# A change to a kernel

A Trainium2 kernel in Tile for eight cores. Each change is traced through the code before it is run; then its result is given, and at the end why.

## The inputs

From the reference program:

~~~python
D_MODEL = 2048
BATCH = 1
SEQ = 256
DEPTH = 1
MIX_WIDTH = D_MODEL
POOL_WIDTH = MIX_WIDTH // 2
POOL_WINDOWS = (2, 4, 8, 16)
POOL_GROUP = POOL_WIDTH // len(POOL_WINDOWS)
ATTN_WIDTH = MIX_WIDTH - POOL_WIDTH
HEAD_DIM = 128
N_HEADS = ATTN_WIDTH // HEAD_DIM
DILATED_PATTERNS = ((128, 1), (512, 4), (2048, 16))
MAX_WINDOW = max(w for w, _ in DILATED_PATTERNS)
Q_BLOCK = 128
IN_WIDTH = POOL_WIDTH + 3 * ATTN_WIDTH
D_FF = 4 * D_MODEL
NORM_EPS = 1e-6
kernel_name = "hybrid_pool_dilated_attn_block"
_drawn_inputs = setup_float32
def setup_float32(seed: int = 0) -> dict:
    key = jax.random.key(0)
    ks = jax.random.split(key, 12)
    f32 = jnp.float32
    x = jax.random.normal(ks[0], (BATCH, SEQ, D_MODEL), f32)
    norm_mix_g = 1.0 + 0.05 * jax.random.normal(ks[1], (DEPTH, D_MODEL), f32)
    w_in = jax.random.normal(ks[2], (DEPTH, D_MODEL, IN_WIDTH), f32) * D_MODEL ** -0.5
    pool_w = jax.random.normal(ks[3], (DEPTH, len(POOL_WINDOWS), POOL_GROUP, POOL_GROUP), f32) * POOL_GROUP ** -0.5
    pool_scale = 1.0 + 0.1 * jax.random.normal(ks[4], (DEPTH, POOL_WIDTH), f32)
    pool_out_norm_g = 1.0 + 0.05 * jax.random.normal(ks[5], (DEPTH, POOL_WIDTH), f32)
    attn_out_norm_g = 1.0 + 0.05 * jax.random.normal(ks[6], (DEPTH, ATTN_WIDTH), f32)
    w_out = jax.random.normal(ks[7], (DEPTH, MIX_WIDTH, D_MODEL), f32) * MIX_WIDTH ** -0.5
    norm_mlp_g = 1.0 + 0.05 * jax.random.normal(ks[8], (DEPTH, D_MODEL), f32)
    w_up = jax.random.normal(ks[9], (DEPTH, D_MODEL, D_FF), f32) * D_MODEL ** -0.5
    w_down = jax.random.normal(ks[10], (DEPTH, D_FF, D_MODEL), f32) * D_FF ** -0.5
    norm_final_g = 1.0 + 0.05 * jax.random.normal(ks[11], (D_MODEL,), f32)
    return {"x": x, "norm_mix_g": norm_mix_g, "w_in": w_in, "pool_w": pool_w,
            "pool_scale": pool_scale, "pool_out_norm_g": pool_out_norm_g,
            "attn_out_norm_g": attn_out_norm_g, "w_out": w_out, "norm_mlp_g": norm_mlp_g,
            "w_up": w_up, "w_down": w_down, "norm_final_g": norm_final_g}
def setup_float32(seed=0):
    import zlib
    import numpy as np
    out = dict(_drawn_inputs(seed))
    spreads = {}
    factors = {}
    for name, (base, spread) in spreads.items():
        noise = np.random.default_rng([zlib.crc32(name.encode()), seed]).standard_normal(out[name].shape)
        drawn = base * np.exp(spread * noise) if base else spread * noise
        out[name] = __import__('jax').numpy.asarray(drawn.astype(out[name].dtype))
    for name, factor in factors.items():
        out[name] = (out[name] * factor).astype(out[name].dtype)
    return out
def setup_inputs():
    return {k: jnp.asarray(v).astype(jnp.bfloat16) for k, v in setup_float32(0).items()}
~~~

## The kernel

This version passes the check below.

~~~python
import ml_dtypes
import numpy as np
import concourse.bass as bass
from concourse import mybir
from concourse.libnrt import CoreAddress, get_dma_mask_from_physical, logical_to_physical_core_id
G8 = [list(range(8))]
BF = mybir.dt.bfloat16
F32 = mybir.dt.float32
ALU = mybir.AluOpType
ACT = mybir.ActivationFunctionType
AX = mybir.AxisListType
EPS = 1e-6
NEG = -1.0e30
PARTNERS = (4, 5, 6, 7, 1, 2, 3, 0)
def input_shard_spec():
    X = ("core_a", "core_b", "hbm")
    H = ("hbm", "core_a", "core_b")
    return {
        "x": (None, None, "hbm"),
        "norm_mix_g": (None, "hbm"),
        "w_in": (None, "hbm", None),
        "pool_w": (None, ("core_a", "core_b"), None, "hbm"),
        "pool_scale": (None, X),
        "pool_out_norm_g": (None, X),
        "attn_out_norm_g": (None, X),
        "w_out": (None, None, H),
        "norm_mlp_g": (None, H),
        "w_up": (None, None, X),
        "w_down": (None, X, None),
        "norm_final_g": (H,),
    }
def col_block(rank):
    return 4 * (rank % 2) + rank // 2
def rank_of_block(cb):
    return 2 * (cb % 4) + cb // 4
def attention_bias():
    p = np.arange(128)[:, None]
    j = np.arange(256)[None, :]
    d = 128 + p - j
    cnt = (d <= 128).astype(np.float64) + (d % 4 == 0) + (d % 16 == 0)
    cnt = np.where(d >= 0, cnt, 0)
    ln = np.where(cnt > 0, np.log(np.maximum(cnt, 1)), NEG)
    sl = 2.0 ** -np.arange(1, 9)
    return (ln[None] - sl[:, None, None] * d[None]).astype(np.float32)
def pool_operators():
    res = np.zeros((4, 128, 384))
    s = np.arange(128)[:, None]
    for g, w in enumerate((2, 4, 8, 16)):
        t = np.arange(256)[None, :]
        e = t - s
        res[g, :, 0:256] = ((e >= 0) & (e < w)) / np.minimum(t + 1, w) - (e == 0)
        e = e[:, 0:128]
        res[g, :, 256:384] = ((e >= 0) & (e < w)) / w - (e == 0)
    return res.astype(np.float32)
def kernel(tc, ins, outs):
    nc = tc.nc
    out = outs[0]
    V, S, P, T = nc.vector, nc.scalar, nc.gpsimd, nc.tensor
    c_bias = nc.inline_tensor(attention_bias().reshape(1024, 256))
    c_pool = nc.inline_tensor(pool_operators().reshape(512, 384).astype(ml_dtypes.bfloat16))
    c_idb = nc.inline_tensor(np.eye(128, dtype=np.float32).astype(ml_dtypes.bfloat16))
    steps = []
    def at(t, f):
        steps.append((t, len(steps), f))
    def run():
        for _, _, f in sorted(steps, key=lambda e: e[:2]):
            f()
        steps.clear()
    with tc.sbuf_pool(name="c", bufs=1) as cp, tc.sbuf_pool(name="w", bufs=1) as wp, tc.sbuf_pool(
        name="t", bufs=3
    ) as tp, tc.psum_pool(name="ps", bufs=8) as pp:
        pid_s = nc.sync.partition_id()
        pid_v = nc.vector.partition_id()
        def psum():
            return pp.tile([128, 512], F32, name="ps", tag="ps")
        def psum_b():
            return pp.tile([128, 1024], BF, name="psb", tag="ps")
        chain = []
        def load(dst, src, depth=3):
            i = nc.sync.dma_start(out=dst, in_=src)
            if depth and len(chain) >= depth:
                tc.add_manual_dep(
                    i.ins,
                    chain[-depth].ins.name,
                    mybir.DependencyInfo(mybir.DependencyClass.Sync, mybir.DependencyReason.DATA),
                    reason="pace the weight stream",
                )
            chain.append(i)
        x_sb = cp.tile([128, 2, 1024], BF, name="x_sb")
        idb = cp.tile([128, 128], BF, name="idb")
        gmv = cp.tile([8, 128], BF, name="gmv")
        vec = cp.tile([5, 128], BF, name="vec")
        nc.scalar.dma_start(out=gmv[:], in_=ins["norm_mix_g"][0].rearrange("(k p) -> k p", p=128))
        nc.sync.dma_start(out=idb[:], in_=c_idb[:, :])
        for b in range(2):
            nc.sync.dma_start(out=x_sb[:, b], in_=ins["x"][0, b * 128 : b * 128 + 128, :])
        w_in = ins["w_in"][0].rearrange("(k p) c -> p k c", p=128)
        wi = {}
        for n, off in (("q", 1024), ("k", 2048), ("v", 3072), ("u", 0)):
            for c in range(2):
                wi[n, c] = wp.tile([128, 4, 256], BF, name=f"wi_{n}{c}")
                load(wi[n, c][:], w_in[:, 4 * c : 4 * c + 4, bass.ds((pid_s // 2) * 256 + off, 256)], depth=4)
        for lo, n, key in ((0, 2, "norm_mlp_g"), (2, 1, "pool_scale"), (3, 1, "pool_out_norm_g"), (4, 1, "attn_out_norm_g")):
            nc.sync.dma_start(out=vec[lo : lo + n, :], in_=ins[key][0].rearrange("(k p) -> k p", p=128))
        bias = cp.tile([128, 256], F32, name="bias")
        load(bias[:], c_bias[bass.ds(pid_s * 128, 128), :])
        at_ = cp.tile([128, 384], BF, name="at")
        load(at_[:], c_pool[bass.ds((pid_s // 2) * 128, 128), :])
        pw = cp.tile([128, 2, 128], BF, name="pw")
        load(pw[:], ins["pool_w"][0, 0].rearrange("(p k) f -> p k f", k=2))
        w_o = ins["w_out"][0].rearrange("(k p) c -> p k c", p=128)
        wo = []
        for i in range(8):
            wo.append(wp.tile([128, 2, 256], BF, name=f"wo{i}"))
            load(wo[i][:], w_o[:, 2 * i : 2 * i + 2], depth=4)
        w_up = ins["w_up"][0].rearrange("(k p) c -> p k c", p=128)
        wu = {}
        for c in range(4):
            n = 2 if c < 2 else 4
            for i in range(16 // n):
                w = wp.tile([128, n, 256], BF, name=f"wu{c}_{i}")
                load(w[:], w_up[:, n * i : n * i + n, 256 * c : 256 * c + 256], depth=4)
                for k in range(n):
                    wu[c, n * i + k] = w[:, k]
        g3 = cp.tile([128, 256], BF, name="g3")
        load(g3[:], ins["norm_final_g"][:].unsqueeze(0).to_broadcast([128, 256]))
        w_dn = ins["w_down"][0].rearrange("(k p) c -> p k c", p=128)
        wd = {}
        bits = [pid_s % 2, (pid_s // 2) % 2, pid_s // 4]
        for j, m in enumerate(PARTNERS):
            flip = [(1 - bits[i]) if m >> i & 1 else bits[i] for i in range(3)]
            for i in range(2):
                wd[j, i] = wp.tile([128, 4, 256], BF, name=f"wd{j}_{i}")
                load(wd[j, i][:], w_dn[:, 4 * i : 4 * i + 4, bass.ds(flip[0] * 1024 + flip[1] * 256 + flip[2] * 512, 256)], depth=4)
        ssx = cp.tile([128, 2], F32, name="ssx")
        ssx_r = cp.tile([128, 2], F32, name="ssx_r")
        st = [cp.tile([128, 2, 3, 128], BF, name=f"st{b}") for b in range(2)]
        st_r = [cp.tile([128, 3, 128], BF, name=f"st_r{b}") for b in range(2)]
        us = [cp.tile([128, 256], BF, name=f"us{b}") for b in range(2)]
        us_r = [cp.tile([128, 256], BF, name=f"us_r{b}") for b in range(2)]
        yA = [cp.tile([128, 128], BF, name=f"yA{b}") for b in range(2)]
        yP = [cp.tile([128, 128], BF, name=f"yP{b}") for b in range(2)]
        yA_all = [cp.tile([128, 8, 128], BF, name=f"yAa{b}") for b in range(2)]
        yP_all = [cp.tile([128, 8, 128], BF, name=f"yPa{b}") for b in range(2)]
        ssy = [cp.tile([128, 2], F32, name=f"ssy{b}") for b in range(2)]
        ssy_all = [cp.tile([128, 8, 2], F32, name=f"ssya{b}") for b in range(2)]
        x1T = [[cp.tile([128, 128], BF, name=f"x1T{b}{c}") for c in range(2)] for b in range(2)]
        x1T_all = [[cp.tile([128, 8, 128], BF, name=f"x1Ta{b}{c}") for c in range(2)] for b in range(2)]
        ss2 = [cp.tile([128, 1], F32, name=f"ss2{b}") for b in range(2)]
        ss2_all = [cp.tile([128, 8, 1], F32, name=f"ss2a{b}") for b in range(2)]
        prt_in = {(b, j): cp.tile([128, 256], BF, name=f"prti{b}_{j}") for b in range(2) for j in range(7)}
        fin = [cp.tile([128, 256], BF, name=f"fin{b}") for b in range(2)]
        fin_all = [cp.tile([128, 8, 256], BF, name=f"fina{b}") for b in range(2)]
        ss3 = [cp.tile([128, 1], F32, name=f"ss3{b}") for b in range(2)]
        ss3_all = [cp.tile([128, 8, 1], F32, name=f"ss3a{b}") for b in range(2)]
        warm = cp.tile([128, 512], BF, name="warm")
        V.memset(warm[:], 0.0)
        mh = cp.tile([128, 2], F32, name="mh")
        V.memset(mh[:], -0.5)
        for b in range(2):
            V.memset(fin_all[b][:].rearrange("p r f -> p (r f)").bitcast(F32), 0.0)
            V.memset(ss3_all[b][:], 0.0)
        ones = cp.tile([128, 1], BF, name="ones")
        V.memset(ones[:], 1.0)
        eps = cp.tile([128, 1], F32, name="eps")
        V.memset(eps[:], EPS)
        actw = cp.tile([128, 1], F32, name="actw")
        S.activation(out=actw[:], in_=mh[:, 0:1], func=ACT.Exp)
        groups = [[ssx_r], *[[t] for t in st_r], *[[t] for t in us_r]]
        for b in range(2):
            groups += [[yA_all[b]], [yP_all[b]], [ssy_all[b]], [x1T_all[b][0]], [x1T_all[b][1]], [ss2_all[b]], [fin_all[b], ss3_all[b]]]
        groups += [[t] for t in prt_in.values()]
        sem_no = {id(t): i for i, g in enumerate(groups) for t in g}
        shared = [t[:] for g in groups for t in g]
        with tc.collective(replica_groups=G8, shared_outs=shared, sems=len(groups)) as cc, tc.manual_schedule(
            engines={mybir.EngineType.PE, mybir.EngineType.Activation, mybir.EngineType.DVE, mybir.EngineType.Pool}
        ):
            def sem(t):
                return cc.sems[sem_no[id(t)]]
            def gather(dst, src, pattern="R p f -> S p R f"):
                inc = cc.remote_dma_broadcast_einops(dst[:], src[:], remote_sem=sem(dst), repeat=pattern)
                cc.wait_inc(sem(dst), 16, acquire=[dst[:]])
            def arms():
                for arm in tc.SwitchCoreId([mybir.EngineType.Pool], n=256):
                    rank = arm.logical % 8
                    base = arm.logical - rank
                    me = logical_to_physical_core_id(arm.logical, arm.node_id_4)
                    def to(r, base=base, me=me, node=arm.node_id_4):
                        ph = logical_to_physical_core_id(base + r, node)
                        a = CoreAddress.from_physical(ph)
                        return dict(pid=a.pnc, routing_id=a.rid, dma_engine_mask=get_dma_mask_from_physical(me, ph))
                    def frm(r, base=base, me=me, node=arm.node_id_4):
                        return bin(get_dma_mask_from_physical(logical_to_physical_core_id(base + r, node), me)).count("1")
                    yield rank, to, frm
            def swap(dst, src_of):
                for rank, to, frm in arms():
                    cc.remote_dma(dst[:], src_of(rank ^ 1), remote_sem=sem(dst), **to(rank ^ 1))
                    cc.wait_inc(sem(dst), frm(rank ^ 1), acquire=[dst[:]])
            D = {}
            xT = [cp.tile([128, 8, 128], BF, name=f"xT{b}") for b in range(2)]
            xres = cp.tile([128, 2, 256], BF, name="xres")
            junk = cp.tile([128, 1024], BF, name="junk")
            def warmup():
                z = psum()
                T.matmul(z[:], lhsT=warm[:, 0:128], rhs=warm[:], start=True, stop=True)
            for i in range(5):
                at(9.0 + 0.4 * i, warmup)
            def gmt():
                pv = psum_b()
                T.transpose(pv[:, 0:8], gmv[:], idb[0:8, 0:8])
                gm = cp.tile([128, 8], F32, name="gm")
                V.tensor_copy(out=gm[:], in_=pv[:, 0:8])
                D["gm"] = gm
                idf = cp.tile([128, 128], F32, name="idf")
                P.tensor_copy(out=idf[:], in_=idb[:])
                D["idf"] = idf
            at(11.3, gmt)
            def vect():
                pv = psum_b()
                T.transpose(pv[:, 0:5], vec[:], idb[0:5, 0:5])
                vecT = cp.tile([128, 5], F32, name="vecT")
                V.tensor_copy(out=vecT[:], in_=pv[:, 0:5])
                pscg = cp.tile([128, 1], F32, name="pscg")
                V.tensor_tensor(out=pscg[:], in0=vecT[:, 2:3], in1=vecT[:, 3:4], op=ALU.mult)
                D.update(g2=vecT[:, 0:2], psc=vecT[:, 2:3], aog=vecT[:, 4:5], pscg=pscg)
                V.tensor_copy(out=xres[:], in_=x_sb[:, :, bass.ds((pid_v // 2) * 256, 256)])
            at(20.3, vect)
            def xt(b, t0):
                def tr():
                    pt = psum_b()
                    for k in range(8):
                        T.transpose(pt[:, k * 128 : k * 128 + 128], x_sb[:, b, k * 128 : k * 128 + 128], idb[:])
                    for h in range(2):
                        V.tensor_tensor(
                            out=xT[b][:, 4 * h : 4 * h + 4],
                            in0=pt[:, 512 * h : 512 * h + 512].rearrange("p (k t) -> p k t", k=4),
                            in1=D["gm"][:, 4 * h : 4 * h + 4].unsqueeze(2).to_broadcast([128, 4, 128]),
                            op=ALU.mult,
                        )
                    S.activation(out=junk[:], in_=x_sb[:, b], func=ACT.Square, scale=2048.0 ** -0.5, accum_out=ssx[:, b : b + 1])
                at(t0, tr)
            xt(0, 11.4)
            xt(1, 12.2)
            at(13.6, lambda: swap(ssx_r, lambda r: ssx[:]))
            def rx_():
                rx = cp.tile([128, 2], F32, name="rx")
                V.scalar_tensor_tensor(out=rx[:], in0=ssx[:], scalar=EPS, in1=ssx_r[:], op0=ALU.add, op1=ALU.add)
                P.tensor_tensor(out=rx[:], in0=rx[:], in1=mh[:], op=ALU.pow)
                rxs = cp.tile([128, 2], F32, name="rxs")
                V.tensor_scalar(out=rxs[:], in0=rx[:], scalar1=128.0 ** -0.5, scalar2=None, op0=ALU.mult)
                D.update(rx=rx, rxs=rxs)
            def rb_():
                z = psum()
                for b in range(2):
                    T.matmul(
                        z[:, b * 128 : b * 128 + 128], lhsT=D["rx"][:, b : b + 1].to_broadcast([128, 128]), rhs=D["idf"][:], start=True, stop=True
                    )
                rb = cp.tile([128, 256], F32, name="rb")
                V.tensor_copy(out=rb[:], in_=z[:, 0:256])
                D["rb"] = rb
            at(15.3, rx_)
            at(16.7, rb_)
            def proj(n, b, t0, evict):
                key = n, b
                def mms(i):
                    def go():
                        if i == 0:
                            D[key] = psum()
                        z = D[key]
                        if n in "qk":
                            hd, k2 = i // 4, i % 4 * 2
                            for k in (k2, k2 + 1):
                                T.matmul(
                                    z[:, hd * 128 : hd * 128 + 128],
                                    lhsT=wi[n, k // 4][:, k % 4, hd * 128 : hd * 128 + 128],
                                    rhs=xT[b][:, k],
                                    start=k == 0,
                                    stop=k == 7,
                                )
                        else:
                            T.matmul(z[:, 0:256], lhsT=xT[b][:, i], rhs=wi[n, i // 4][:, i % 4], start=i == 0, stop=i == 7)
                    return go
                for i in range(8):
                    at(t0 + 0.131 * i, mms(i))
                def ev():
                    z = D[key][:, 0:256]
                    evict(z)
                at(t0 + 1.1, ev)
            def heads(z):
                return z.rearrange("p (h t) -> p h t", h=2)
            def ev_q(b):
                return lambda z: S.activation(out=st[b][:, :, 0, :], in_=heads(z), func=ACT.Copy)
            def ev_k(b):
                return lambda z: V.tensor_tensor(
                    out=st[b][:, :, 1, :],
                    in0=heads(z),
                    in1=D["rb"][:, b * 128 : b * 128 + 128].unsqueeze(1).to_broadcast([128, 2, 128]),
                    op=ALU.mult,
                )
            def ev_v(b):
                return lambda z: S.activation(out=st[b][:, :, 2, :], in_=heads(z), func=ACT.Copy, scale=D["rx"][:, b : b + 1])
            def ev_u(b):
                return lambda z: S.activation(out=us[b][:], in_=z, func=ACT.Copy, scale=D["rx"][:, b : b + 1])
            qkv = [cp.tile([128, 3, 128], BF, name=f"qkv{b}") for b in range(2)]
            u_sb = [cp.tile([128, 256], BF, name=f"u_sb{b}") for b in range(2)]
            sq = [cp.tile([128, 2, 128], BF, name=f"sq{b}") for b in range(2)]
            d_sb = [cp.tile([128, 2, 128], BF, name=f"d_sb{b}") for b in range(2)]
            def attention(i, t0):
                nj = 128 * (i + 1)
                t = {}
                def add():
                    V.tensor_tensor(
                        out=qkv[i][:].unsqueeze(1), in0=st[i][:, bass.ds(pid_v % 2, 1)], in1=st_r[i][:].unsqueeze(1), op=ALU.add
                    )
                def scores():
                    t["s"] = psum()
                    for j in range(i + 1):
                        T.matmul(t["s"][:, j * 128 : j * 128 + 128], lhsT=qkv[i][:, 0], rhs=qkv[j][:, 1], start=True, stop=True)
                def biased():
                    t["sc"] = tp.tile([128, 256], F32, name="sc")
                    V.scalar_tensor_tensor(
                        out=t["sc"][:, 0:nj], in0=t["s"][:, 0:nj], scalar=D["rxs"][:, i : i + 1], in1=bias[:, 256 - nj : 256], op0=ALU.mult, op1=ALU.add
                    )
                    t["nm"] = tp.tile([128, 1], F32, name="nm")
                    V.reduce_max(out=t["nm"][:], in_=t["sc"][:, 0:nj], axis=AX.X, negate=True)
                def expo():
                    t["pr"] = tp.tile([128, 256], BF, name="pr")
                    t["den"] = tp.tile([128, 1], F32, name="den")
                    S.activation(out=t["pr"][:, 0:nj], in_=t["sc"][:, 0:nj], func=ACT.Exp, bias=t["nm"][:], accum_out=t["den"][:])
                def norm():
                    V.reciprocal(out=t["den"][:], in_=t["den"][:])
                    V.tensor_scalar(out=t["pr"][:, 0:nj], in0=t["pr"][:, 0:nj], scalar1=t["den"][:], scalar2=None, op0=ALU.mult)
                def trans():
                    t["pt"] = psum_b()
                    for j in range(i + 1):
                        T.transpose(t["pt"][:, j * 128 : j * 128 + 128], t["pr"][:, j * 128 : j * 128 + 128], idb[:])
                def tcopy():
                    t["pT"] = tp.tile([128, 256], BF, name="pT")
                    V.tensor_copy(out=t["pT"][:, 0:nj], in_=t["pt"][:, 0:nj])
                def values():
                    t["o"] = psum()
                    for j in range(i + 1):
                        T.matmul(t["o"][:, 0:128], lhsT=qkv[j][:, 2], rhs=t["pT"][:, j * 128 : j * 128 + 128], start=j == 0, stop=j == i)
                def done():
                    V.tensor_scalar(out=yA[i][:], in0=t["o"][:, 0:128], scalar1=D["aog"], scalar2=None, op0=ALU.mult)
                    S.activation(out=sq[i][:, 1], in_=t["o"][:, 0:128], func=ACT.Square)
                for dt, f in (
                    (0, add),
                    (0.35, scores),
                    (0.55, biased),
                    (1.2, expo),
                    (1.75, norm),
                    (2.05, trans),
                    (2.3, tcopy),
                    (2.6, values),
                    (2.9, done),
                    (3.2, lambda: gather(yA_all[i], yA[i])),
                ):
                    at(t0 + dt, f)
            def pool(b, t0):
                t = {}
                def add():
                    V.tensor_tensor(out=u_sb[b][:], in0=us[b][:], in1=us_r[b][:], op=ALU.add)
                def mix():
                    t["d"] = psum()
                    for c in range(2):
                        o = t["d"][:, c * 128 : c * 128 + 128]
                        for s in range(b + 1):
                            uc = u_sb[s][:].rearrange("p (f two) -> p two f", two=2)
                            lo = 256 if s else 128 * b
                            T.matmul(o, lhsT=uc[:, c], rhs=at_[:, lo : lo + 128], start=s == 0, stop=s == b)
                def dcopy():
                    S.activation(out=d_sb[b][:].rearrange("p a b -> p (a b)"), in_=t["d"][:, 0:256], func=ACT.Copy)
                def weigh():
                    t["y"] = psum()
                    for c in range(2):
                        T.matmul(t["y"][:, 0:128], lhsT=pw[:, c], rhs=d_sb[b][:, c], start=c == 0, stop=c == 1)
                def done():
                    V.tensor_scalar(out=yP[b][:], in0=t["y"][:, 0:128], scalar1=D["pscg"][:], scalar2=None, op0=ALU.mult)
                    S.activation(out=sq[b][:, 0], in_=t["y"][:, 0:128], func=ACT.Square, scale=D["psc"])
                for dt, f in (
                    (0, add),
                    (0.3, mix),
                    (0.6, dcopy),
                    (1.0, weigh),
                    (1.3, done),
                    (1.6, lambda: gather(yP_all[b], yP[b])),
                ):
                    at(t0 + dt, f)
            def ystats(b, t0):
                def go():
                    ss_ps = psum()
                    for n in range(2):
                        T.matmul(ss_ps[:, n : n + 1], lhsT=sq[b][:, n], rhs=ones[:], start=True, stop=True)
                    V.tensor_scalar(out=ssy[b][:], in0=ss_ps[:, 0:2], scalar1=1.0 / 1024, scalar2=EPS / 8, op0=ALU.mult, op1=ALU.add)
                    gather(ssy_all[b], ssy[b])
                at(t0, go)
            def swap_qkv(b):
                return lambda: swap(st_r[b], lambda r: st[b][:, r % 2].rearrange("p a t -> p (a t)"))
            def swap_u(b):
                return lambda: swap(us_r[b], lambda r: us[b][:])
            proj("q", 0, 13.7, ev_q(0))
            proj("q", 1, 14.75, ev_q(1))
            proj("k", 0, 15.8, ev_k(0))
            proj("v", 0, 16.9, ev_v(0))
            at(18.35, swap_qkv(0))
            proj("k", 1, 17.95, ev_k(1))
            proj("u", 0, 19.0, ev_u(0))
            at(20.45, swap_u(0))
            proj("v", 1, 20.1, ev_v(1))
            at(21.6, swap_qkv(1))
            proj("u", 1, 21.2, ev_u(1))
            at(22.7, swap_u(1))
            attention(0, 19.7)
            pool(0, 21.7)
            ystats(0, 23.7)
            attention(1, 22.9)
            pool(1, 24.0)
            ystats(1, 26.4)
            x1 = [cp.tile([128, 256], F32, name=f"x1_{b}") for b in range(2)]
            def out_proj(b, tA, tP):
                t = {}
                def ry_():
                    ry_s = cp.tile([128, 2], F32, name=f"ry_s{b}")
                    V.reduce_sum(out=ry_s[:], in_=ssy_all[b][:].rearrange("p r f -> p f r"), axis=AX.X)
                    P.tensor_tensor(out=ry_s[:], in0=ry_s[:], in1=mh[:], op=ALU.pow)
                    t["ry"] = ry_s
                def mms(n):
                    def go():
                        if "o" not in t:
                            t["o"] = psum()
                        for k in range(8):
                            kk = n * 8 + k
                            T.matmul(
                                t["o"][:, n * 256 : n * 256 + 256],
                                lhsT=(yP_all, yA_all)[n][b][:, k],
                                rhs=wo[kk // 2][:, kk % 2],
                                start=k == 0,
                                stop=k == 7,
                            )
                    return go
                def first():
                    n, src = (1, t["o"][:, 256:512]) if tA < tP else (0, t["o"][:, 0:256])
                    t["t"] = tp.tile([128, 256], F32, name="x1t")
                    V.scalar_tensor_tensor(out=t["t"][:], in0=src, scalar=t["ry"][:, n : n + 1], in1=xres[:, b], op0=ALU.mult, op1=ALU.add)
                def second():
                    n, src = (0, t["o"][:, 0:256]) if tA < tP else (1, t["o"][:, 256:512])
                    x1b = tp.tile([128, 256], BF, name="x1b")
                    V.scalar_tensor_tensor(out=x1b[:], in0=src, scalar=t["ry"][:, n : n + 1], in1=t["t"][:], op0=ALU.mult, op1=ALU.add)
                    pt = psum_b()
                    for c in range(2):
                        T.transpose(pt[:, c * 128 : c * 128 + 128], x1b[:, c * 128 : c * 128 + 128], idb[:])
                    V.tensor_scalar(out=x1T[b][0][:], in0=pt[:, 0:128], scalar1=D["g2"][:, 0:1], scalar2=None, op0=ALU.mult)
                    gather(x1T_all[b][0], x1T[b][0])
                    S.activation(out=x1T[b][1][:], in_=pt[:, 128:256], func=ACT.Copy, scale=D["g2"][:, 1:2])
                    gather(x1T_all[b][1], x1T[b][1])
                    V.scalar_tensor_tensor(out=x1[b][:], in0=src, scalar=t["ry"][:, n : n + 1], in1=t["t"][:], op0=ALU.mult, op1=ALU.add)
                    junk2 = tp.tile([128, 256], BF, name="junk2")
                    S.activation(out=junk2[:], in_=x1[b][:], func=ACT.Square, scale=2048.0 ** -0.5, accum_out=ss2[b][:])
                    gather(ss2_all[b], ss2[b])
                tm = max(tA, tP)
                at(min(tA, tP) + 0.1, ry_)
                at(tA, mms(1))
                at(tP, mms(0))
                at(tm + 0.9, first)
                at(tm + 1.2, second)
            out_proj(0, 24.7, 25.3)
            out_proj(1, 28.6, 28.4)
            aT = [[cp.tile([128, 128], BF, name=f"aT{b}_{f}") for f in range(8)] for b in range(2)]
            zu = {}
            def up_half(b, f, c):
                def go():
                    if c == 0:
                        zu[b, f] = psum()
                    z = zu[b, f]
                    for cb in range(8):
                        k = 2 * cb + c
                        T.matmul(
                            z[:, 0:128],
                            lhsT=wu[f // 2, k][:, (f % 2) * 128 : (f % 2) * 128 + 128],
                            rhs=x1T_all[b][c][:, rank_of_block(cb)],
                            start=c == 0 and cb == 0,
                            stop=c == 1 and cb == 7,
                        )
                    if c == 1:
                        rl = tp.tile([128, 128], BF, name="rl")
                        S.activation(out=rl[:], in_=z[:, 0:128], func=ACT.Relu)
                        V.tensor_tensor(out=aT[b][f][:], in0=rl[:], in1=rl[:], op=ALU.mult)
                return go
            t0 = 30.5
            for b, c in ((0, 0), (0, 1), (1, 0), (1, 1), (0, 2), (1, 2), (0, 3), (1, 3)):
                for h in range(2):
                    for f in (2 * c, 2 * c + 1):
                        at(t0, up_half(b, f, h))
                        t0 += 0.53
            r2 = []
            def r2_():
                for b in range(2):
                    r = cp.tile([128, 1], F32, name=f"r2{b}")
                    V.reduce_sum(out=r[:], in_=ss2_all[b][:].rearrange("p r f -> p (r f)"), axis=AX.X)
                    V.tensor_scalar(out=r[:], in0=r[:], scalar1=EPS, scalar2=None, op0=ALU.add)
                    V.reciprocal(out=r[:], in_=r[:])
                    r2.append(r)
            at(t0, r2_)
            at(t0, lambda: S.activation(out=actw[:], in_=eps[:], func=ACT.Sqrt))
            own = {}
            def down(b, j):
                def go():
                    if j == 7:
                        z = own[b]
                    else:
                        z = psum()
                    for k in range(8):
                        T.matmul(z[:, 0:256], lhsT=aT[b][k][:], rhs=wd[j, k // 4][:, k % 4], start=j < 7 and k == 0, stop=j < 7 and k == 7)
                    if j < 7:
                        pr_sb = tp.tile([128, 256], BF, name="prt")
                        if j % 2:
                            S.activation(out=pr_sb[:], in_=z[:, 0:256], func=ACT.Copy)
                        else:
                            V.tensor_copy(out=pr_sb[:], in_=z[:, 0:256])
                        dst = prt_in[b, j]
                        for rank, to, frm in arms():
                            cc.remote_dma(dst[:], pr_sb[:], remote_sem=sem(dst), **to(rank ^ PARTNERS[j]))
                            cc.wait_inc(sem(dst), frm(rank ^ PARTNERS[j]), acquire=[dst[:]])
                return go
            def red(b, j):
                def go():
                    if j == 0:
                        own[b] = psum()
                    T.matmul(own[b][:, 0:256], lhsT=idb[:], rhs=prt_in[b, j][:], start=j == 0, stop=j == 6)
                return go
            def finish(b):
                def go():
                    x2 = tp.tile([128, 256], F32, name="x2")
                    V.scalar_tensor_tensor(out=x2[:], in0=own[b][:, 0:256], scalar=r2[b][:], in1=x1[b][:], op0=ALU.mult, op1=ALU.add)
                    junk2 = tp.tile([128, 256], BF, name="junk2")
                    S.activation(out=junk2[:], in_=x2[:], func=ACT.Square, scale=2048.0 ** -0.5, accum_out=ss3[b][:])
                    V.tensor_tensor(out=fin[b][:], in0=x2[:], in1=g3[:], op=ALU.mult)
                    for rank, to, frm in arms():
                        cc.remote_dma(fin_all[b][:, rank], fin[b][:], remote_sem=sem(fin_all[b]), **to(0))
                        cc.remote_dma(ss3_all[b][:, rank], ss3[b][:], remote_sem=sem(fin_all[b]), **to(0))
                        if rank == 0:
                            cc.wait_inc(sem(fin_all[b]), 2 * sum(frm(r) for r in range(8)), acquire=[fin_all[b][:], ss3_all[b][:]])
                return go
            def store(b):
                def go():
                    s3 = tp.tile([128, 1], F32, name="s3")
                    V.reduce_sum(out=s3[:], in_=ss3_all[b][:].rearrange("p r f -> p (r f)"), axis=AX.X)
                    r3 = tp.tile([128, 1], F32, name="r3")
                    S.activation(out=r3[:], in_=s3[:], func=ACT.Sqrt, bias=eps[:])
                    V.reciprocal(out=r3[:], in_=r3[:])
                    for hf in range(2):
                        ob = tp.tile([128, 4, 256], BF, name="ob")
                        src = fin_all[b][:].rearrange("p (q two) f -> p q two f", two=2)[:, :, hf]
                        V.tensor_scalar(out=ob[:], in0=src, scalar1=r3[:], scalar2=None, op0=ALU.mult)
                        eng = nc.scalar if hf else nc.sync
                        eng.dma_start(
                            out=out[0, b * 128 : b * 128 + 128, hf * 1024 : hf * 1024 + 1024], in_=ob[:].rearrange("p q f -> p (q f)")
                        )
                return go
            for j in range(7):
                at(t0 + 1.05 * j, down(0, j))
            for j in range(7):
                at(t0 + 7.4 + 1.18 * j, down(1, j))
                at(t0 + 7.4 + 1.18 * j + 1.1, red(0, j) if j < 5 else lambda: None)
            t1 = t0 + 7.4 + 1.18 * 6
            at(t1 - 0.01, red(0, 5))
            at(t1 - 0.008, down(0, 7))
            at(t1 - 0.006, red(0, 6))
            at(t1 - 0.004, finish(0))
            for j in range(6):
                at(t1 + 1.2 + 0.13 * j, red(1, j))
            at(t1 + 2.0, down(1, 7))
            at(t1 + 3.0, red(1, 6))
            at(t1 + 3.1, finish(1))
            at(t1 + 3.2, store(0))
            at(t1 + 3.3, store(1))
            run()
~~~

## The check

Each version is built for the chip and then run in the instruction-level simulator with its race detector on. The run must end, and the outputs must be finite and agree with the reference within bounds. A version can fail by a data race, a semaphore race, a deadlock, NaN or inf, wrong values, a read of memory that it has not written, or a refusal by the build. The simulator fills memory that was never written with NaN and refuses most reads of bytes that still belong to an earlier tile. Tile gives a tile its slot at its first write; tiles of one tag take their slots in the order in which the code first writes them, while other ready work may be reordered; a deadlock over slots is found when the kernel is built. The race detector takes semaphore waits and drains, with what follows from them, as order. Queue order serves between TensorE's matmuls and transposes, except in the row-tile case below; on another engine it does not order a compute instruction's write after an earlier compute instruction's read, whatever the distance. It also counts as data races, when nothing orders them, two engines on one PSUM bank and 32-partition quadrant, reads included; two matmuls from different row tiles of one tiling mode into one bank and quadrant; and two Pool instructions in which different Q7 cores both read or both write the same 16 partitions, the cores being counted from each operand's start partition. A wait on an engine's compute instruction covers its earlier compute instructions. Most reads of SBUF or PSUM bytes last written under another tensor's name are refused, padding included.

## Change 1, to the kernel above

~~~diff
--- before.py
+++ after.py
@@ -90,8 +90,8 @@
         idb = cp.tile([128, 128], BF, name="idb")
         gmv = cp.tile([8, 128], BF, name="gmv")
         vec = cp.tile([5, 128], BF, name="vec")
+        nc.scalar.dma_start(out=idb[:], in_=c_idb[:, :])
         nc.scalar.dma_start(out=gmv[:], in_=ins["norm_mix_g"][0].rearrange("(k p) -> k p", p=128))
-        nc.sync.dma_start(out=idb[:], in_=c_idb[:, :])
         for b in range(2):
             nc.sync.dma_start(out=x_sb[:, b], in_=ins["x"][0, b * 128 : b * 128 + 128, :])
         w_in = ins["w_in"][0].rearrange("(k p) c -> p k c", p=128)
@@ -172,25 +172,32 @@
         groups += [[t] for t in prt_in.values()]
         sem_no = {id(t): i for i, g in enumerate(groups) for t in g}
         shared = [t[:] for g in groups for t in g]
-        with tc.collective(replica_groups=G8, shared_outs=shared, sems=len(groups)) as cc, tc.manual_schedule(
+        with tc.collective(replica_groups=G8, shared_outs=shared, sems=len(groups) + 1) as cc, tc.manual_schedule(
             engines={mybir.EngineType.PE, mybir.EngineType.Activation, mybir.EngineType.DVE, mybir.EngineType.Pool}
         ):
+            sent = cc.sems[len(groups)]
+            n_sent = [0] * 256
             def sem(t):
                 return cc.sems[sem_no[id(t)]]
             def gather(dst, src, pattern="R p f -> S p R f"):
-                inc = cc.remote_dma_broadcast_einops(dst[:], src[:], remote_sem=sem(dst), repeat=pattern)
+                cc.remote_dma_broadcast_einops(dst[:], src[:], remote_sem=sem(dst), repeat=pattern, local_sem=sent)
+                for r in range(256):
+                    n_sent[r] += nc.gpsimd.remote_dma_broadcast_local_sem_inc
                 cc.wait_inc(sem(dst), 16, acquire=[dst[:]])
             def arms():
-                for arm in tc.SwitchCoreId([mybir.EngineType.Pool], n=256):
+                for core, arm in enumerate(tc.SwitchCoreId([mybir.EngineType.Pool], n=256)):
                     rank = arm.logical % 8
                     base = arm.logical - rank
                     me = logical_to_physical_core_id(arm.logical, arm.node_id_4)
-                    def to(r, base=base, me=me, node=arm.node_id_4):
+                    def to(r, base=base, me=me, core=core, node=arm.node_id_4):
                         ph = logical_to_physical_core_id(base + r, node)
                         a = CoreAddress.from_physical(ph)
-                        return dict(pid=a.pnc, routing_id=a.rid, dma_engine_mask=get_dma_mask_from_physical(me, ph))
+                        mask = get_dma_mask_from_physical(me, ph)
+                        n_sent[core] += bin(mask).count("1")
+                        return dict(pid=a.pnc, routing_id=a.rid, dma_engine_mask=mask, local_sem=sent)
                     def frm(r, base=base, me=me, node=arm.node_id_4):
                         return bin(get_dma_mask_from_physical(logical_to_physical_core_id(base + r, node), me)).count("1")
+                    to.core = core
                     yield rank, to, frm
             def swap(dst, src_of):
                 for rank, to, frm in arms():
@@ -214,7 +221,7 @@
                 idf = cp.tile([128, 128], F32, name="idf")
                 P.tensor_copy(out=idf[:], in_=idb[:])
                 D["idf"] = idf
-            at(11.3, gmt)
+            at(11.7, gmt)
             def vect():
                 pv = psum_b()
                 T.transpose(pv[:, 0:5], vec[:], idb[0:5, 0:5])
@@ -226,10 +233,13 @@
                 V.tensor_copy(out=xres[:], in_=x_sb[:, :, bass.ds((pid_v // 2) * 256, 256)])
             at(20.3, vect)
             def xt(b, t0):
+                t = {}
                 def tr():
-                    pt = psum_b()
+                    t["pt"] = psum_b()
                     for k in range(8):
-                        T.transpose(pt[:, k * 128 : k * 128 + 128], x_sb[:, b, k * 128 : k * 128 + 128], idb[:])
+                        T.transpose(t["pt"][:, k * 128 : k * 128 + 128], x_sb[:, b, k * 128 : k * 128 + 128], idb[:])
+                def ev():
+                    pt = t["pt"]
                     for h in range(2):
                         V.tensor_tensor(
                             out=xT[b][:, 4 * h : 4 * h + 4],
@@ -239,9 +249,10 @@
                         )
                     S.activation(out=junk[:], in_=x_sb[:, b], func=ACT.Square, scale=2048.0 ** -0.5, accum_out=ssx[:, b : b + 1])
                 at(t0, tr)
-            xt(0, 11.4)
-            xt(1, 12.2)
-            at(13.6, lambda: swap(ssx_r, lambda r: ssx[:]))
+                at(t0 + 0.8, ev)
+            xt(0, 11.6)
+            xt(1, 12.5)
+            at(14.0, lambda: swap(ssx_r, lambda r: ssx[:]))
             def rx_():
                 rx = cp.tile([128, 2], F32, name="rx")
                 V.scalar_tensor_tensor(out=rx[:], in0=ssx[:], scalar=EPS, in1=ssx_r[:], op0=ALU.add, op1=ALU.add)
@@ -258,8 +269,8 @@
                 rb = cp.tile([128, 256], F32, name="rb")
                 V.tensor_copy(out=rb[:], in_=z[:, 0:256])
                 D["rb"] = rb
-            at(15.3, rx_)
-            at(16.7, rb_)
+            at(15.7, rx_)
+            at(17.65, rb_)
             def proj(n, b, t0, evict):
                 key = n, b
                 def mms(i):
@@ -399,24 +410,24 @@
                 return lambda: swap(st_r[b], lambda r: st[b][:, r % 2].rearrange("p a t -> p (a t)"))
             def swap_u(b):
                 return lambda: swap(us_r[b], lambda r: us[b][:])
-            proj("q", 0, 13.7, ev_q(0))
-            proj("q", 1, 14.75, ev_q(1))
-            proj("k", 0, 15.8, ev_k(0))
-            proj("v", 0, 16.9, ev_v(0))
-            at(18.35, swap_qkv(0))
-            proj("k", 1, 17.95, ev_k(1))
-            proj("u", 0, 19.0, ev_u(0))
-            at(20.45, swap_u(0))
-            proj("v", 1, 20.1, ev_v(1))
-            at(21.6, swap_qkv(1))
-            proj("u", 1, 21.2, ev_u(1))
-            at(22.7, swap_u(1))
-            attention(0, 19.7)
-            pool(0, 21.7)
-            ystats(0, 23.7)
-            attention(1, 22.9)
-            pool(1, 24.0)
-            ystats(1, 26.4)
+            proj("q", 0, 14.5, ev_q(0))
+            proj("q", 1, 15.55, ev_q(1))
+            proj("k", 0, 16.6, ev_k(0))
+            proj("v", 0, 17.9, ev_v(0))
+            at(19.4, swap_qkv(0))
+            proj("k", 1, 18.95, ev_k(1))
+            proj("u", 0, 20.0, ev_u(0))
+            at(21.5, swap_u(0))
+            proj("v", 1, 21.05, ev_v(1))
+            at(22.6, swap_qkv(1))
+            proj("u", 1, 22.1, ev_u(1))
+            at(23.6, swap_u(1))
+            attention(0, 21.3)
+            pool(0, 23.3)
+            ystats(0, 25.4)
+            attention(1, 24.3)
+            pool(1, 25.3)
+            ystats(1, 27.8)
             x1 = [cp.tile([128, 256], F32, name=f"x1_{b}") for b in range(2)]
             def out_proj(b, tA, tP):
                 t = {}
@@ -464,8 +475,8 @@
                 at(tP, mms(0))
                 at(tm + 0.9, first)
                 at(tm + 1.2, second)
-            out_proj(0, 24.7, 25.3)
-            out_proj(1, 28.6, 28.4)
+            out_proj(0, 26.8, 27.3)
+            out_proj(1, 30.0, 29.4)
             aT = [[cp.tile([128, 128], BF, name=f"aT{b}_{f}") for f in range(8)] for b in range(2)]
             zu = {}
             def up_half(b, f, c):
@@ -487,7 +498,7 @@
                         S.activation(out=rl[:], in_=z[:, 0:128], func=ACT.Relu)
                         V.tensor_tensor(out=aT[b][f][:], in0=rl[:], in1=rl[:], op=ALU.mult)
                 return go
-            t0 = 30.5
+            t0 = 31.5
             for b, c in ((0, 0), (0, 1), (1, 0), (1, 1), (0, 2), (1, 2), (0, 3), (1, 3)):
                 for h in range(2):
                     for f in (2 * c, 2 * c + 1):
@@ -513,7 +524,7 @@
                     for k in range(8):
                         T.matmul(z[:, 0:256], lhsT=aT[b][k][:], rhs=wd[j, k // 4][:, k % 4], start=j < 7 and k == 0, stop=j < 7 and k == 7)
                     if j < 7:
-                        pr_sb = tp.tile([128, 256], BF, name="prt")
+                        pr_sb = cp.tile([128, 256], BF, name=f"prt{b}_{j}")
                         if j % 2:
                             S.activation(out=pr_sb[:], in_=z[:, 0:256], func=ACT.Copy)
                         else:
@@ -575,4 +586,8 @@
             at(t1 + 3.1, finish(1))
             at(t1 + 3.2, store(0))
             at(t1 + 3.3, store(1))
+            def drain():
+                for rank, to, frm in arms():
+                    cc.wait_inc(sent, n_sent[to.core], acquire_for_writing=[fin[1][:]], block_collective=True)
+            at(t1 + 3.15, drain)
             run()
~~~

### Trace

1. The hunks in order.
 - The `idb` load moves from the SP queue to the ACT queue, ahead of `gmv`.
 - `sems` grows by one. `sent` and `n_sent` are new. `gather` and `to()` pass `local_sem=sent` and count. `arms()` enumerates arms and sets `to.core`.
 - `gmt` moves to 11.7.
 - `xt` is split into `tr` and `ev` (PSUM tile `psb`, tag `ps`). New times for `xt`, the `ssx_r` swap, `rx_` and `rb_`.
 - New times for all `proj`, swaps, `attention`, `pool`, `ystats`, `out_proj` and the MLP `t0`.
 - `pr_sb` moves from `tp` (3 slots) to `cp`, names `prt{b}_{j}`.
 - `drain` is new, at `t1 + 3.15`.

2. `idb` load. It writes the same 128x256 bytes before `gmt` and `tr` read them. The Trainium skill ("DMA: Bandwidth & Descriptors") lists ACT as an HWDGE issuer for plain copies, so the operand is legal. The two DMAs here on one queue are unordered, but they write different tiles and each reader has its own dependency. Closed.

3. Semaphore count. Groups: 1 + 2 + 2 = 5, plus 2 x 7 = 14, plus 14 `prt_in` = 33. `sems` is now 34 and `sent` is index 33. No entry of `sem_no` reaches 33, so `sent` is not shared with an arrival semaphore. 34 is far below 256, and Tile's own 27 still fit.

4. Does the count in `n_sent` match the sends?
 - `gather` adds the builder's own constant once per broadcast for every arm. The broadcasts are outside the arms, so every core issues each: per b `yA`, `yP`, `ssy`, two `x1T` and `ss2`, 12 in all.
 - `to()` adds the popcount of the mask to `n_sent[core]`, once per call, and `core=core` is bound as a default, so late binding does no harm. Each `to` call feeds exactly one `remote_dma`: 1 + 2 + 2 swaps, 14 in `down`, 2 x 2 in `finish`, so 23 per arm.
 - In `finish`, `**to(0)` is called twice for two DMAs, counted twice. `frm` does not touch `n_sent`.
 - The receive side already counts one increment per engine in the mask, and a send signals by the same engines. That the local semaphore takes one per engine too is inside the builder; the printed lines are consistent with it.

5. Are all sends counted before the wait is built? `drain` runs at `t1 + 3.15`; the last sends are in `finish(1)` at `t1 + 3.1`. `store(0)` at `t1 + 3.2` and `store(1)` send nothing. In `drain`, `arms()` yields a new `to` whose `core` index is the same enumeration position, so arm 0 reads `n_sent[0]` and arm 255 reads `n_sent[255]`. `drain` never calls `to`, so the count is final.

6. Can the wait on `sent` be met by other increments? It is the only wait that the kernel writes on that semaphore, and it demands the full total. A partial set cannot reach it, and no clear appears. No semaphore race follows.

7. Could `drain` hang across cores? A local completion needs only the core's own sends; destinations need no further action. Pool on rank 0 first waits for the `fin_all[1]` arrivals, which other ranks send in `finish(1)` before their `drain`. There is no cycle. `block_collective=True` has no later collective operation behind it; the stores use SP and ACT and depend on `fin_all`.

8. With `local_sem`, does anything rewrite a source while its send is in flight? Sources: `ssx` (two columns, at `ev` 12.4 and 13.3, swap at 14.0), `st`, `us`, `yA`, `yP`, `ssy`, `x1T`, `ss2`, `fin`, `ss3`. Each is a `cp` tile, every part of it written once and never afterwards. The only rotating source was `pr_sb`, whose fourth use would rewrite slot 0. Now `prt0_0` to `prt1_6` are 14 distinct names, none equal to `prti{b}_{j}`, each written once. No write follows an unfinished read. `acquire_for_writing=[fin[1][:]]` names one tile, but no other source is rewritten.

9. Space. `prt` goes from 1,536 to 7,168 bytes per partition, up 5,632. Weights: 16,384 + 8,192 + 32,768 + 32,768 = 90,112. `cp` large tiles come to about 76,800 with the new ones. `tp` is 3 x 7,424 = 22,272. The sum is about 189,200 plus small tiles, against about 212,992. It fits by over 20,000 bytes.

10. New times at the front. `tr(0)` 11.6, `gmt` 11.7, `ev(0)` 12.4, `tr(1)` 12.5, `ev(1)` 13.3. `D["gm"]` exists before `ev(0)` reads it. `t["pt"]` belongs to each `xt` call. Swap 14.0 follows both `ssx` columns. `rx_` 15.7 sets `rx` before `rb_` 17.65, and `idf` exists from 11.7. `ev_k(0)` runs at 16.6 + 1.1 = 17.7, only 0.05 after `rb_`; `D["rb"]` is set. The last `k` matmul is at 17.517, before `rb_`. `ev_v(0)` is at 19.0.

11. Swaps against evictions. `swap_qkv(0)` 19.4: q 15.6, k 17.7, v 19.0. `swap_u(0)` 21.5: u 21.1. `swap_qkv(1)` 22.6: k 20.05, v 22.15. `swap_u(1)` 23.6: u 23.2. Consumers: `attention(0)` add 21.3, `pool(0)` add 23.3, `attention(1)` add 24.3, `pool(1)` add 25.3. All follow their swaps; `vect` 20.3 precedes `aog` at 24.2 and `pscg` at 24.6.

12. Statistics and output projection. `ystats(0)` 25.4 follows both `sq[0]` writes (24.2, 24.6); `ystats(1)` 27.8 follows 27.2 and 26.6. `ry_` is at 26.9 and 29.5, after those gathers. `mms(1)` for b=0 at 26.8 follows the `yA` gather at 24.5; `mms(0)` at 27.3 follows 24.9. For b=1: 29.4 after the `yP` gather at 26.9, 30.0 after 27.5. `first` and `second` choose the same halves, since 26.8 < 27.3 and 30.0 > 29.4 as before. `second(1)` at 31.2 precedes `t0 = 31.5`.

13. PSUM slots: tile n finds a slot if the readers of tile n-8 and of all earlier tiles are already issued. Warmups are 0-4, `xt0` 5, `gmt` 6, `xt1` 7, q0 8, q1 9, k0 10, `rb` 11, v0 12, k1 13 (`xt0` read at 12.4), u0 14, `vect` 15, v1 16 (q0 read 15.6), scores0 17, u1 18 (k0 read 17.7). Middle: mix0 20, values0 21, weigh0 22, scores1 23, `ystats0` 24, mix1 25, weigh1 26 (u1 read 23.2), trans1 27, projection0 28 (mix0 read 23.9), values1 29. Then `ystats1` 30, transposes0 31 (scores1 read 24.85), projection1 32, transposes1 33. The first `zu` is 34 (weigh1 read 26.6); the `zu` at 36 follows projection0, read by 28.5; 40 follows projection1, read at 31.2. The `down`/`red`/`own` order is relative to `t0` and keeps its offsets. No slot cycle.

14. Weighing. Data dependencies, slots, space and source reuse close. The riskiest new access is the single wait on `sent`, closed by `n_sent[core] += bin(mask).count("1")` beside each send and by the broadcast constant. What remains is how the builder treats the local semaphore. Forecast: the version passes.

Verdict before the run: it passes the check (chance of passing: 83 in 100).

### Result

The version passed the check.

## Why change 1 passed

A near version deadlocked:

~~~text
concourse.bass_interp.DeadlockException: Deadlock detected!
 Core 5 deadlocked waiting for Sem97 (barrier_Pool_Activation_PE_DVE_SP_release), sem=0 is_ge 1 in instruction I-19613
 Core 5 deadlocked waiting for Sem134 (collective_33_88), sem=464 is_ge 8896 in instruction I-13643
~~~

From that version to this one:

~~~diff
--- before.py
+++ after.py
@@ -177,25 +177,26 @@
         ):
             sent = cc.sems[len(groups)]
-            n_sent = [0] * 8
+            n_sent = [0] * 256
             def sem(t):
                 return cc.sems[sem_no[id(t)]]
             def gather(dst, src, pattern="R p f -> S p R f"):
                 cc.remote_dma_broadcast_einops(dst[:], src[:], remote_sem=sem(dst), repeat=pattern, local_sem=sent)
-                for r in range(8):
+                for r in range(256):
                     n_sent[r] += nc.gpsimd.remote_dma_broadcast_local_sem_inc
                 cc.wait_inc(sem(dst), 16, acquire=[dst[:]])
             def arms():
-                for arm in tc.SwitchCoreId([mybir.EngineType.Pool], n=256):
+                for core, arm in enumerate(tc.SwitchCoreId([mybir.EngineType.Pool], n=256)):
                     rank = arm.logical % 8
                     base = arm.logical - rank
                     me = logical_to_physical_core_id(arm.logical, arm.node_id_4)
-                    def to(r, base=base, me=me, rank=rank, node=arm.node_id_4):
+                    def to(r, base=base, me=me, core=core, node=arm.node_id_4):
                         ph = logical_to_physical_core_id(base + r, node)
                         a = CoreAddress.from_physical(ph)
                         mask = get_dma_mask_from_physical(me, ph)
-                        n_sent[rank] += bin(mask).count("1")
+                        n_sent[core] += bin(mask).count("1")
                         return dict(pid=a.pnc, routing_id=a.rid, dma_engine_mask=mask, local_sem=sent)
                     def frm(r, base=base, me=me, node=arm.node_id_4):
                         return bin(get_dma_mask_from_physical(logical_to_physical_core_id(base + r, node), me)).count("1")
+                    to.core = core
                     yield rank, to, frm
             def swap(dst, src_of):
@@ -588,5 +589,5 @@
             def drain():
                 for rank, to, frm in arms():
-                    cc.wait_inc(sent, n_sent[rank], acquire_for_writing=[fin[1][:]], block_collective=True)
+                    cc.wait_inc(sent, n_sent[to.core], acquire_for_writing=[fin[1][:]], block_collective=True)
             at(t1 + 3.15, drain)
             run()
~~~

The place most easily broken is the total that `drain` demands of `sent`. It runs as a real Pool wait because of `block_collective=True`, so a total that no core can reach hangs it. `arms()` builds 256 arms, but a core executes only one. Each arm's sends must therefore be counted apart: `n_sent[core] += bin(mask).count("1")`, read back through `n_sent[to.core]`, with `n_sent = [0] * 256`.

The near version keyed the counts by `rank`, which takes 8 values, so 32 arms added into each entry. Its message shows this on Core 5: `sem=464 is_ge 8896` on `collective_33_88`, and slot 33 is `sent`, index `len(groups)`. The difference is 8432 = 31 x 272. So 272 is one arm's point-to-point total and 464 - 272 = 192 is the broadcasts, 12 x 16. Then 192 + 32 x 272 = 8896 exactly. The split is inferred from the two printed numbers and assumes the 32 arms of a rank count alike. The semaphore held one core's complete sends; the wait asked for 32 arms' worth. The barrier wait in the message likely follows from it.

Separately, 14 `prt{b}_{j}` tiles, each written once, leave no send source to be rewritten. That one core runs one arm is read from `tc.SwitchCoreId` in the code, and the printed 464, far short of 32 arms' worth, fits it; the numbers come from the message.

On a chip. No chip run of this version is shown, and a pass in the simulator leaves that open.

The trace in hindsight. Steps 4 and 5 decided it: each send is counted beside its call, a point-to-point send in its own arm, before `drain` is built. Step 7 is false in "Pool on rank 0 first waits for the `fin_all[1]` arrivals": that `cc.wait_inc` has no `block_collective`, so it executes nothing itself, and later accesses of the acquired buffers wait. The absence of a cycle still stands. Recounts agree elsewhere: 33 groups, 12 broadcasts, 23 sends per arm, 189,184 bytes, tile numbers 0 to 34. Step 4 left open whether the local semaphore gains one per engine in the mask; the pass settles that the total is reached, and the near run's 464 fits. The broadcast constant is not printed; 16 is inferred.

To carry over. When a count of sends is accumulated at build time inside `tc.SwitchCoreId` arms and later waited for with `block_collective=True`, check that it is keyed by the arm and not by a rank that several arms share, and that every send is counted before the wait is built.
